# A change to a kernel

A Trainium2 kernel in raw Bass for eight cores. Each change is traced through the code before it is run; then its result is given, and at the end why.

## The inputs

From the reference program:

~~~python
D_MODEL = 1024
BATCH = 16
SEQ = 256
DEPTH = 2
DEC_BATCH = 8
DEC_SEQ = 2048
PAST_LEN = 256
EPS = 1e-6
NEG_INF = -1e30
GRID_W = 64
N_A_LAYERS = (DEPTH + 1) // 2
N_C_LAYERS = DEPTH // 2
H_A = 4
DK_A = 128
DV_A = 128
A_KEY = H_A * DK_A
A_WIDTH = H_A * DV_A
HGRN_CHUNK = 32
H_B = 8
DH_B = 64
B_WIDTH = H_B * DH_B
NA_KH = 8
NA_KW = 16
NA_COL_BLOCK = 16
NA_BAND = NA_COL_BLOCK + NA_KW
NA_N_COL_BLOCKS = GRID_W // NA_COL_BLOCK
CTX_Q_BLOCK = 128
EVEN_SPLITS = (A_KEY, A_KEY, A_KEY, A_WIDTH, A_WIDTH, B_WIDTH, B_WIDTH, B_WIDTH, B_WIDTH)
EVEN_IN = 3 * A_KEY + 2 * A_WIDTH + 4 * B_WIDTH
W_C = 1024
H_C = 8
BW_C = W_C // H_C
CONV_W = 4
RG_C = 8.0
def setup_inputs(seed: int = 0) -> dict:
    key = jax.random.key(seed)
    ks = jax.random.split(key, 24)
    def nrm(k, shape, s):
        return jax.random.normal(k, shape, jnp.float32) * s
    x_prompt = nrm(ks[0], (BATCH, SEQ, D_MODEL), 1.0)
    x_sample = nrm(ks[1], (DEC_BATCH, DEC_SEQ, D_MODEL), 1.0)
    state_hgrn = nrm(ks[2], (DEC_BATCH, N_A_LAYERS, 2, H_A, DK_A, DV_A), 0.5)
    cache_na_k = nrm(ks[3], (DEC_BATCH, N_A_LAYERS, H_B, PAST_LEN, DH_B), 1.0)
    cache_na_v = nrm(ks[4], (DEC_BATCH, N_A_LAYERS, H_B, PAST_LEN, DH_B), 1.0)
    state_rglru = nrm(ks[5], (DEC_BATCH, N_C_LAYERS, 2, W_C), 0.5)
    c = nrm(ks[6], (DEC_BATCH, D_MODEL), 1.0)
    c_ctx = nrm(ks[7], (D_MODEL,), 1.0)
    norm_gain = 1.0 + nrm(ks[8], (DEPTH, D_MODEL), 0.02)
    w_mod = nrm(ks[9], (DEPTH, D_MODEL, 3 * D_MODEL), D_MODEL ** -0.5)
    b_mod = nrm(ks[10], (DEPTH, 3 * D_MODEL), 0.02)
    w_in_even = nrm(ks[11], (N_A_LAYERS, D_MODEL, EVEN_IN), D_MODEL ** -0.5)
    w_out_even = nrm(ks[12], (N_A_LAYERS, A_WIDTH + B_WIDTH, D_MODEL), (A_WIDTH + B_WIDTH) ** -0.5)
    hgrn_lb_logits = nrm(ks[13], (2, N_A_LAYERS + 1, A_KEY), 0.5)
    hgrn_out_gain = 1.0 + nrm(ks[14], (N_A_LAYERS, H_A, DV_A), 0.02)
    na_rel_bias = nrm(ks[15], (N_A_LAYERS, H_B, 2 * NA_KH - 1, 2 * NA_KW - 1), 0.1)
    w_in_odd = nrm(ks[16], (N_C_LAYERS, D_MODEL, 2 * W_C), D_MODEL ** -0.5)
    w_out_odd = nrm(ks[17], (N_C_LAYERS, W_C, D_MODEL), W_C ** -0.5)
    conv_w = nrm(ks[18], (N_C_LAYERS, CONV_W, W_C), CONV_W ** -0.5)
    conv_b = nrm(ks[19], (N_C_LAYERS, W_C), 0.02)
    rg_gate_w = nrm(ks[20], (N_C_LAYERS, 2, 2, H_C, BW_C, BW_C), BW_C ** -0.5)
    rg_gate_b = nrm(ks[21], (N_C_LAYERS, 2, 2, W_C), 0.02)
    a_pow = jax.random.uniform(ks[22], (N_C_LAYERS, 2, W_C), jnp.float32, 0.9, 0.999)
    a_base = a_pow ** (1.0 / RG_C)
    rg_lambda = jnp.log(a_base) - jnp.log1p(-a_base)
    final_gain = 1.0 + nrm(ks[23], (D_MODEL,), 0.02)
    return {'x_prompt': x_prompt, 'x_sample': x_sample, 'state_hgrn': state_hgrn,
            'cache_na_k': cache_na_k, 'cache_na_v': cache_na_v, 'state_rglru': state_rglru,
            'c': c, 'c_ctx': c_ctx, 'norm_gain': norm_gain, 'w_mod': w_mod, 'b_mod': b_mod,
            'w_in_even': w_in_even, 'w_out_even': w_out_even, 'hgrn_lb_logits': hgrn_lb_logits,
            'hgrn_out_gain': hgrn_out_gain, 'na_rel_bias': na_rel_bias,
            'w_in_odd': w_in_odd, 'w_out_odd': w_out_odd, 'conv_w': conv_w, 'conv_b': conv_b,
            'rg_gate_w': rg_gate_w, 'rg_gate_b': rg_gate_b, 'rg_lambda': rg_lambda,
            'final_gain': final_gain}
~~~

## The kernel

This version passes the check below. Parts that the changes do not touch are left out, as marked.

~~~python
import numpy as np
import concourse.bass as bass
import concourse.mybir as mybir
from concourse.bass_utils import run_bass_kernel_spmd
F32 = mybir.dt.float32
BF16 = mybir.dt.bfloat16
AF = mybir.ActivationFunctionType
ALU = mybir.AluOpType
EPS = 1e-6
class Sig:
    def __init__(self, nc, name, book, whole):
        self.sem = nc.alloc_semaphore(name=name)
# ... lines 13 to 15 left out
    def up(self, key, by=1):
        self.n += by
        self.book[key] = self.n
        return self.sem, by
    def at(self, key):
        return self.sem, self.book[key] if self.whole else 1
# ... lines 22 to 31 left out
    def wait_ge(self, sem, value):
        k = id(sem)
        if self.seen.get(k, 0) < value:
            self.e.wait_ge(sem, value)
            self.seen[k] = value
# ... lines 37 to 42 left out
    def f32(self, n):
        n = (n + 1) // 2 * 2
        assert self.off + n <= self.n, (self.name, self.off, n, self.n)
        v = self.t[:, self.off:self.off + n]
        self.off += n
        return v
    def bf16(self, n):
        m = (n + 3) // 4 * 2
        assert self.off + m <= self.n, (self.name, self.off, m, self.n)
        v = self.t[:, self.off:self.off + m].bitcast(BF16)
        self.off += m
        return v[:, 0:n]
    def reset(self):
        self.off = 0
V_COND, V_NG, V_BMOD, V_LBL, V_OG, V_CW, V_CB, V_GB, V_LAM, V_SRG, NV = 0, 16, 32, 80, 96, 100, 132, 140, 172, 188, 204
SEQS = [(0, 2048, 0, [(0, 2048, -1)]), (2048, 512, 1, [(0, 256, 0), (256, 256, 1)])]
BANDS = [0, 8, 24, 32]
def build_once(book, whole):
    nc = bass.Bass("TRN2", target_bir_lowering=False)
    sg = Signals(nc, book, whole)
    def din(name, shape):
        return nc.dram_tensor(name, list(shape), F32, kind="ExternalInput").ap()
    def dout(name, shape):
        return nc.dram_tensor(name, list(shape), F32, kind="ExternalOutput").ap()
# ... lines 67 to 71 left out
    rows = din("rows", [128, 3072])
# ... lines 73 to 76 left out
    w_out_e = din("w_out_e", [1024, 1024])
    w_in_o = din("w_in_o", [1024, 2048])
    w_out_o = din("w_out_o", [1024, 1024])
# ... lines 80 to 84 left out
    o_rg = dout("o_rg", [2, 2, 1024])
    xres = nc.dram_tensor("xres", [2560, 1024], F32, kind="Internal").ap()
    gscr = nc.dram_tensor("gscr", [2, 128, 2048], F32, kind="Internal").ap()
    psum = nc.alloc_psum_tensor("psum", [128, 4096], F32).ap()
    banks = [psum[:, 512 * i:512 * (i + 1)] for i in range(8)]
    PA = Arena(nc, "persist", 25700)
    LA = Arena(nc, "phase", 27400)
# ... lines 92 to 96 left out
    ident_f, ones_f, masks = cst[:, 0:128], cst[:, 128:256], cst[:, 256:512].rearrange("p (d t) -> p d t", d=2)
    ident_b = PA.bf16(128)
# ... lines 99 to 111 left out
    rgfin = PA.f32(32).rearrange("p (s d c) -> p s d c", s=2, d=2)
# ... lines 113 to 123 left out
    plan = [("pre",)]
# ... lines 125 to 131 left out
    for hp in range(4):
# ... lines 133 to 146 left out
    def lay(ph):
        LA.reset()
        L = NS()
# ... lines 150 to 162 left out
        if kind == "hgrn":
# ... lines 164 to 173 left out
            L.N = [[LA.f32(128) for _ in range(9)] for _ in range(2)]
# ... lines 175 to 178 left out
            L.gs = [LA.bf16(512) for _ in range(5)]
            L.sq = LA.f32(512)
            L.rs = [LA.f32(512) for _ in range(2)]
            L.t1 = LA.f32(512)
            L.AB = [[LA.f32(64).rearrange("p (a n) -> p a n", a=2) for _ in range(2)] for _ in range(2)]
# ... lines 184 to 195 stand in the diff
            L.KcT = [LA.bf16(256) for _ in range(2)]
            L.Vc = [LA.bf16(512).rearrange("p (c h m) -> p c h m", c=2, h=2) for _ in range(2)]
            L.rd = LA.f32(512)
# ... lines 199 to 216 stand in the diff
    lays = [lay(ph) for ph in plan]
    def hg_units(h):
        return [(1, h, 0), (0, h, 1), (0, h, 0)]
# ... lines 220 to 233 left out
    def hg_place(si, d, n):
        N = 32 if si == 0 else 8
# ... lines 236 to 319 left out
    AT_KINDS = [("P", 0)] + [k for b in range(4) for k in (("C", b), ("R", 2 * b), ("R", 2 * b + 1))]
    AT_STEPS = [(hp, *k) for hp in range(4) for k in AT_KINDS]
    def at_step(hp, *k):
        return 13 * hp + AT_KINDS.index(k)
    def at_block(n):
        hp, kind, i = AT_STEPS[n]
        return 5 * hp + (0 if kind == "P" else 1 + (i if kind == "C" else i // 2))
    def at_first(n):
        return AT_STEPS[n][1] != "R"
    def at_last(n):
        return AT_STEPS[n][1] == "P" or (AT_STEPS[n][1] == "R" and AT_STEPS[n][2] % 2 == 1)
# ... lines 331 to 333 left out
        return list(range(max(a - 1, 0), min(a + 1, 7) + 1))
    def at_bias(a):
        return [(0, 256, 256), (256, 768, 256)] if a == 0 else [(0, 1024, 256), (256, 256, 256)] if a == 7 else [(0, 0, 768)]
# ... lines 337 to 357 stand in the diff
    AT_X = at_extra()
    at_turns = [x for n in range(-1, 52) for half in AT_X[n] for x in half]
    at_turn = {x: i for i, x in enumerate(at_turns)}
    at_vt = [x for x in at_turns if x[0] == "T"]
    def at_vtbuf(L, hp, b):
        return L.VT[at_vt.index(("T", hp, b)) % 2]
    def at_xbank(x):
        return banks[6 + at_turn[x] % 2]
    def at_taken(x):
        return sg["at_taken_act" if x[0] in ("G", "N", "T") else "at_taken_dve"].at(x)
# ... lines 368 to 376 left out
    def at_o(hh, a, j):
        return grid(banks[4 + hh])[:, 4 * (a % 2):4 * (a % 2) + 4, 16 * j:16 * j + 16]
    def rg_turn(c, d, b, gt):
        return 25 * c + (10 * d + 2 * b + gt if gt is not None else 20 + b)
    def rg_s(L, c, d):
        return L.a[(2 * c + 2) % 3] if d == 0 else L.u[(c + 1) % 2][1]
# ... lines 383 to 386 left out
        return 0 if i < 16 else 1
    def out_x(L, i):
# ... lines 389 to 394 stand in the diff
        def mm8(out, w, c0, n, rhs_of, last):
            for k in range(8):
                ins = pe.matmul(out, lhsT=w[:, k, c0:c0 + n], rhs=rhs_of(k), start=k == 0, stop=k == 7)
            ins.then_inc(*last)
        def turn_tile(p, i, L):
            q.wait_ge(*sg["xn"].at((p, i)))
            if i >= 4 and i % 4 == 0:
# ... lines 402 to 408 stand in the diff
                w = L.wm[cb % 2]
                q.wait_ge(*sg["silub"].at(0))
                q.wait_ge(*sg["wm_dve"].at((l, cb)))
                q.wait_ge(*sg["wm_act"].at((l, cb)))
                if cb < 4:
                    for jj in range(4):
# ... lines 415 to 417 left out
                        for k in range(8):
                            ins = pe.matmul(banks[2 + j % 2][:, 0:2], lhsT=w[:, k, jj * 128:(jj + 1) * 128], rhs=L.silub[:, k, :], start=k == 0, stop=k == 7)
                        ins.then_inc(*sg["mod_mm"].up((l, j)))
                else:
                    q.wait_ge(*sg["screp"].at(0))
                    for c in range(2):
                        if (l, cb) > (0, 4):
                            q.wait_ge(*sg["gate_bc"].at((l, 4, c) if cb == 5 else (0, 5, c)))
                        for k in range(8):
                            ins = pe.matmul(banks[c], lhsT=L.screp[:, k, c, :], rhs=w[:, k, :], start=k == 0, stop=k == 7)
# ... lines 428 to 436 left out
        def hgrn(p, L):
# ... lines 438 to 444 left out
            def V(i):
# ... lines 446 to 453 left out
            def G(si, h, b):
                wait_w(q, ("hg", h))
                mm8(turn("G", si, h, b), wslot["hg", h], 384, 128, lambda k: hTs[si][:, k, 512 * b:512 * (b + 1)], sg["hg_gmm"].up((si, h, b)))
            def Q(u, b):
# ... lines 458 to 526 left out
        def attn(p, L):
# ... lines 528 to 558 left out
            def S(n):
                hp, kind, i = AT_STEPS[n]
                QT, KT = L.QT[hp % 2], L.KT[hp % 2]
# ... lines 562 to 582 left out
                else:
                    for ci, ch in enumerate(at_chunks(i)):
                        q.wait_ge(*sg["at_taken_dve"].at(("K", hp, ch // 2)))
                        for j in range(4):
                            for hh in range(2):
# ... lines 588 to 591 left out
                                if ch == at_chunks(i)[-1] and j == 3:
                                    ins.then_inc(*sg["at_s"].up((n, hh)))
            def PV(n):
# ... lines 595 to 598 left out
                elif kind == "P":
                    q.wait_ge(*sg["at_taken_dve"].at(("V", hp, 4)))
                else:
                    for ch in at_chunks(i):
                        q.wait_ge(*sg["at_taken_dve"].at(("V", hp, ch // 2)))
                for hh in range(2):
# ... lines 605 to 611 left out
                    elif kind == "P":
                        for seg in range(2):
                            for c in range(2):
                                ins = pe.matmul(banks[4 + hh][:, 256 * seg:256 * (seg + 1)], lhsT=L.Vp[:, 2 * seg + c, hh, :], rhs=P[:, 512 * seg + 256 * c:512 * seg + 256 * (c + 1)], start=c == 0, stop=c == 1)
# ... lines 616 to 623 left out
            for n in range(52):
# ... lines 625 to 627 left out
                if n >= 1:
                    PV(n - 1)
                for x in AT_X[n][1]:
# ... lines 631 to 636 stand in the diff
                    if i >= 2:
                        q.wait_ge(*sg["out_res"].at((p, i - 2, half)))
                    for k in range(8):
                        q.wait_ge(*sg["woutg"].at((p, c, k)))
                        ins = pe.matmul(banks[2 * (i % 2) + half], lhsT=yT_all[:, k, 128 * i:128 * (i + 1)], rhs=L.woutg[c][:, k, 512 * half:512 * (half + 1)], start=k == 0, stop=k == 7)
# ... lines 642 to 647 left out
        def rg(p, L):
# ... lines 649 to 661 left out
            def gates(c, d, b):
                q.wait_ge(*sg["rg_xcb"].at((c, b // 4)))
# ... lines 664 to 682 left out
        for p, ph in enumerate(plan):
# ... lines 684 to 686 left out
    def act_program(act):
# ... lines 688 to 718 left out
        def hgrn(p, L):
# ... lines 720 to 734 left out
            def LN(u, d):
# ... lines 736 to 744 left out
                act.activation(out=dst, in_=halves(L.th[d][:, 0:64 * n], n), func=AF.Ln, scale=nhoml[:, d, u[1]:u[1] + 1],
                               bias=fbias[:, d, u[1]:u[1] + 1]).then_inc(*sg["hg_ln"].up((u, d)))
# ... lines 747 to 764 left out
            def MC(si, h, d, g):
                if d == 1 and h >= 1:
                    q.wait_ge(*sg["hg_o"].at((si, h - 1, g, 1)))
                for n in hg_blocks(d, g):
                    j = hg_place(si, d, n)
                    link = hg_link(si, h, d, j)
                    if not hg_starts(si, j):
                        if j == 0:
                            q.wait_ge(*sg["hg_Sx"].at((h, d)))
                            src = L.Sx[d]
                        else:
                            q.wait_ge(*sg["hg_N"].at((si, h, d, j - 1)))
                            src = hg_state(L, d, link - 1)
# ... lines 778 to 814 left out
        def attn(p, L):
            def X(x):
# ... lines 817 to 835 left out
                elif x[0] == "N":
# ... lines 837 to 839 left out
                    q.wait_ge(*sg["at_x"].at(x))
                    act.activation(out=L.stage[n % 2], in_=at_xbank(x), func=AF.Copy).then_inc(*sg["at_taken_act"].up(x))
            def E(n, hh):
# ... lines 843 to 845 left out
                if kind == "R":
                    w = 256 * len(at_chunks(i))
                    q.wait_ge(*sg["at_add"].at((n, hh)))
                    act.activation(out=L.P[hh][n % 2][:, 0:w], in_=L.sb[hh][:, 0:w], func=AF.Exp).then_inc(*sg["at_p"].up((n, hh)))
                else:
                    q.wait_ge(*sg["at_s"].at((n, hh)))
                    act.activation(out=L.P[hh][n % 2], in_=psum[:, 1024 * hh:1024 * (hh + 1)], func=AF.Exp).then_inc(*sg["at_p"].up((n, hh)))
            def D(n):
# ... lines 854 to 857 left out
                for hh in range(2):
                    q.wait_ge(*sg["at_pv"].at((n, hh)))
                    act.activation(out=rd[64 * hh:64 * hh + 64, :], in_=banks[4 + hh][64 - 64 * hh:128 - 64 * hh, :], func=AF.Ln).then_inc(*sg["at_ln"].up((m, hh)))
# ... lines 861 to 864 left out
            for n in range(52):
# ... lines 866 to 870 left out
                    D(n - 1)
                for x in AT_X[n][1]:
# ... lines 873 to 878 stand in the diff
                if l == 0 and i >= 5 and i % 4 == 1:
                    turned(p, 1, i // 4 - 1)
            if l == 0:
                turned(p, 1, 4)
        def rg(p, L):
            def tap(c):
                xc = L.xc[c % 2]
                for s_, cols in ((0, slice(0, 2048)), (1, slice(2048, 2560))):
                    for b in (range(4) if s_ == 0 else (4,)):
                        q.wait_ge(*sg["rg_xmm"].at((c, b)))
                    if c >= 2:
                        q.wait_ge(*sg["rg_v"].at((c - 2, 1)))
                        q.wait_ge(*sg["rg_xcb"].at((c - 2, s_)))
                    act.activation(out=xc[:, cols], in_=psum[:, cols], func=AF.Identity, scale=cw[:, 2, c:c + 1],
                                   bias=vt[:, V_CB + c:V_CB + c + 1]).then_inc(*sg["rg_tap"].up((c, s_)))
            def tanh(c, d):
                a, u = L.a[(2 * c + d) % 3], L.u[c % 2][d]
                if 2 * c + d >= 3:
                    before = 2 * c + d - 3
                    q.wait_ge(*sg["rg_scan"].at((before // 2, before % 2)))
                if c >= 1:
                    q.wait_ge(*sg["rg_mul"].at((c - 1, d)))
                if c >= 2 and d == 0:
                    q.wait_ge(*sg["rg_y"].at(c - 2))
                for b in range(5):
                    for gt, dst in ((0, a), (1, u)):
                        q.wait_ge(*sg["rg_gtmm"].at((c, d, b, gt)))
                        act.activation(out=dst[:, RG_BLOCKS[b]], in_=banks[5 + rg_turn(c, d, b, gt) % 3], func=AF.Tanh, scale=0.5,
                                       bias=gbh[:, d, gt, c:c + 1]).then_inc(*sg["rg_taken"].up((c, d, b, gt)))
            def silu(c, b):
                if b == 0 and c >= 1:
                    q.wait_ge(*sg["rg_y"].at(c - 1))
                q.wait_ge(*sg["rg_gmm"].at((c, b)))
                act.activation(out=L.gs[:, RG_BLOCKS[b]], in_=banks[5 + rg_turn(c, 0, b, None) % 3], func=AF.Silu).then_inc(*sg["rg_taken"].up((c, 0, b, None)))
            def decay(c):
                for d in range(2):
                    a = L.a[(2 * c + d) % 3]
                    q.wait_ge(*sg["rg_taken"].at((c, d, 4, 1)))
                    act.activation(out=a, in_=a, func=AF.Exp, scale=cc4[:, d, c:c + 1], bias=cc4[:, d, c:c + 1]).then_inc(*sg["rg_a"].up((c, d)))
                for d in range(2):
                    q.wait_ge(*sg["rg_a"].at((c, d)))
                    if c >= 1:
                        q.wait_ge(*(sg["rg_scan"].at((c - 1, 1)) if d == 0 else sg["rg_sum"].at(c - 1)))
                    act.activation(out=rg_s(L, c, d), in_=L.a[(2 * c + d) % 3], func=AF.Square).then_inc(*sg["rg_a2"].up((c, d)))
                for d in range(2):
                    s_ = rg_s(L, c, d)
# ... lines 925 to 945 left out
        act.activation(out=cc1, in_=cc1, func=AF.Ln, bias=1.0).then_inc(*sg["cc_sp"].up(0))
        for p, ph in enumerate(plan):
# ... lines 948 to 950 left out
    def dve_program(dve):
        q = Once(dve)
        def tt(out, in0, in1, op):
            return dve.tensor_tensor(out=out, in0=in0, in1=in1, op=op)
        def ts(out, in0, s1, op0, s2=None, op1=None):
            if op1 is None:
                return dve.tensor_scalar(out=out, in0=in0, scalar1=s1, scalar2=None, op0=op0)
            return dve.tensor_scalar(out=out, in0=in0, scalar1=s1, scalar2=s2, op0=op0, op1=op1)
        def stt(out, in0, s, in1, op0, op1):
            return dve.scalar_tensor_tensor(out=out, in0=in0, scalar=s, in1=in1, op0=op0, op1=op1)
        def scan(out, d0, d1, initial):
            return dve.tensor_tensor_scan(out=out, data0=d0, data1=d1, initial=initial, op0=ALU.mult, op1=ALU.add)
        def turned(p, l, g):
            q.wait_ge(*sg["xnT"].at((p, 4 * g + 3)))
            q.wait_ge(*sg["Amod"].at(l))
            c = out_cond(4 * g)
            for k in range(4, 8):
                ins = ts(hT_all[:, k, 512 * g:512 * (g + 1)], out_turned(k), Amod[:, l, c, k:k + 1], ALU.mult, s2=fm[:, l, k, c:c + 1], op1=ALU.add)
            ins.then_inc(*sg["hT_dve"].up((p, g)))
        def scale_rows(p, i, xt, L):
            ssq, rstd = L.stats[:, 2 * i:2 * i + 1], L.stats[:, 2 * i + 1:2 * i + 2]
# ... lines 972 to 980 stand in the diff
                if n >= 2:
                    l0, cb0 = PRE_W[n - 2][1:]
                    q.wait_ge(*(sg["mod_mm"].at((l0, 4 * cb0 + 3)) if cb0 < 4 else sg["gate_mm"].at((l0, cb0, 1))))
                q.wait_ge(*sg[f"wraw{2 * (n % 2)}"].at((p, n)))
                dve.tensor_copy(out=L.wm[cb % 2][:, 0:4, :], in_=L.raw[2 * (n % 2)]).then_inc(*sg["wm_dve"].up((l, cb)))
            def take(l, cb):
                if cb < 4:
                    for j in range(4 * cb, 4 * cb + 4):
                        q.wait_ge(*sg["mod_mm"].at((l, j)))
                        ts(fm[:, l, j, :], banks[2 + j % 2][:, 0:2], bmod[:, l, j:j + 1], ALU.add).then_inc(*sg["fm"].up((l, j)))
                    if cb == 3:
                        q.wait_ge(*sg["fm"].at((l, 15)))
                        for c in range(2):
                            ins = stt(Amod[:, l, c, :], fm[:, l, 8:16, c], 1.0, ngain[:, l, :], ALU.add, ALU.mult)
# ... lines 995 to 997 left out
                if l == 1:
                    q.wait_ge(*sg["gscr"].at(0))
                for c in range(2):
                    q.wait_ge(*sg["gate_mm"].at((l, cb, c)))
                    n0 = (cb - 4) * 512
                    tt(L.gate_bc[:, c, n0:n0 + 512], banks[c], L.rowt[:, 1024 * l + n0:1024 * l + n0 + 512], ALU.add).then_inc(*sg["gate_bc"].up((l, cb, c)))
# ... lines 1004 to 1029 left out
        def hgrn(p, L):
# ... lines 1031 to 1038 left out
            def K(u, d):
# ... lines 1040 to 1110 left out
            def CH(si, h, d, g):
                m = hg_nth["KV", si, h, d, g]
                q.wait_ge(*sg["hg_kv"].at((m, "all")))
                for n in hg_blocks(d, g):
# ... lines 1115 to 1122 left out
                    else:
                        if j == 0:
                            q.wait_ge(*sg["hg_Sx"].at((h, d)))
                            src = L.Sx[d]
                        else:
                            q.wait_ge(*sg["hg_N"].at((si, h, d, j - 1)))
                            src = hg_state(L, d, link - 1)
# ... lines 1130 to 1154 left out
        def attn(p, L):
            def X(x):
                bk = at_xbank(x)
                if x[0] in ("Q", "K"):
# ... lines 1159 to 1164 left out
                    else:
                        KT = L.KT[hp % 2][:, 1024 * b:]
# ... lines 1167 to 1200 left out
            def Y(n):
# ... lines 1202 to 1204 left out
                if m >= 1:
                    q.wait_ge(*sg["at_y"].at(m - 1))
                for hh in range(2):
                    hs = slice(64 * hh, 64 * hh + 64)
                    tt(num[hs, :], banks[4 + hh][hs, :], L.rd[hs, :], ALU.mult).then_inc(*sg["at_num"].up((m, hh)))
                q.wait_ge(*sg["at_num"].at((m, 1)))
                q.wait_ge(*sg["at_taken_act"].at(("G", hp, 4 if m % 5 == 0 else m % 5 - 1)))
                tt(yT_all[:, 4 + hp, at_cols(m)], num, L.gs[hp % 2][:, at_cols(m)], ALU.mult).then_inc(*sg["at_y"].up(m))
# ... lines 1213 to 1224 left out
        def out(p, l, L):
            def add(i):
                q.wait_ge(*sg[f"xin{i // 2 % 3}"].at((p, i // 2)))
                xt = out_x(L, i)
                for half in range(2):
                    hsl = slice(512 * half, 512 * (half + 1))
                    q.wait_ge(*sg["out_mm"].at((p, i, half)))
                    tt(xt[:, hsl], banks[2 * (i % 2) + half], xt[:, hsl], ALU.add).then_inc(*sg["out_res"].up((p, i, half)))
            def final(i):
                xt = out_x(L, i)
                ssq, rstd = L.stats[:, 2 * i:2 * i + 1], L.stats[:, 2 * i + 1:2 * i + 2]
                q.wait_ge(*sg["rms"].at((p, i)))
                dve.reciprocal(out=rstd, in_=ssq).then_inc(*sg["rstd"].up((p, i)))
                q.wait_ge(*sg["rstd"].at((p, i)))
                stt(xt, xt, rstd, L.fg, ALU.mult, ALU.mult).then_inc(*sg["y_rows"].up((p, i)))
            def scale(i):
                if l == 1:
                    final(i)
# ... lines 1243 to 1264 stand in the diff
        def rg(p, L):
            def taps(c):
                xc = L.xc[c % 2]
                for s_, (t0, T, n) in enumerate(((0, 2048, 1), (2048, 256, 2))):
                    xb = psum[:, t0:t0 + n * T].rearrange("p (s t) -> p s t", s=n)
                    xo = xc[:, t0:t0 + n * T].rearrange("p (s t) -> p s t", s=n)
                    q.wait_ge(*sg["rg_tap"].at((c, s_)))
                    for j, (o0, o1, i0, i1) in ((0, (2, T, 0, T - 2)), (1, (1, T, 0, T - 1)), (3, (0, T - 1, 1, T))):
                        if j:
                            q.wait_ge(*sg["rg_tap3"].at((c, s_, 0 if j == 1 else 1)))
                        ins = stt(xo[:, :, o0:o1], xb[:, :, i0:i1], cw[:, j, c:c + 1], xo[:, :, o0:o1], ALU.mult, ALU.add)
                        if j < 3:
                            ins.then_inc(*sg["rg_tap3"].up((c, s_, j)))
                    ins.then_inc(*sg["rg_xc"].up((c, s_)))
            def v(c, d):
                u = L.u[c % 2][d]
                q.wait_ge(*sg["rg_taken"].at((c, d, 4, 1)))
                q.wait_ge(*sg["rg_xc"].at((c, 1)))
# ... lines 1283 to 1288 stand in the diff
                    if d == 0:
                        ins = scan(u[:, sl], a[:, sl], u[:, sl], init)
# ... lines 1291 to 1296 stand in the diff
                tt(yT_all[:, c, :], L.u[c % 2][0], L.gs, ALU.mult).then_inc(*sg["rg_y"].up(c))
            taps(0)
            for c in range(8):
# ... lines 1300 to 1305 stand in the diff
                    taps(c + 1)
                if c >= 1:
# ... lines 1308 to 1313 stand in the diff
        dve.tensor_copy(out=ident_b, in_=ident_f).then_inc(*sg["cbf"].up(0))
        q.wait_ge(*sg["vt"].at(0))
        tt(lb, lbl[:, :, 0, :], lbl[:, :, 1, :], ALU.subtract).then_inc(*sg["lb_diff"].up(0))
        q.wait_ge(*sg["lb"].at(0))
        ts(oml, lb, -1.0, ALU.mult, s2=1.0, op1=ALU.add).then_inc(*sg["oml"].up(0))
        q.wait_ge(*sg["oml"].at(0))
        ts(homl, oml, 0.5, ALU.mult, s2=1e-30, op1=ALU.max).then_inc(*sg["homl"].up(0))
        ts(nhoml, oml, -0.5, ALU.mult).then_inc(*sg["homl"].up(1))
        ts(fbias, lb, 1.2e-7, ALU.max).then_inc(*sg["homl"].up(2))
        q.wait_ge(*sg["homl"].at(2))
        dve.reciprocal(out=rhoml, in_=homl).then_inc(*sg["hconst"].up(0))
        tt(fbias, fbias, nhoml, ALU.subtract).then_inc(*sg["hconst"].up(1))
        q.wait_ge(*sg["cc_sp"].at(0))
        ts(cc4, cc1, -4.0, ALU.mult)
        ts(gbh, gb, 0.5, ALU.mult)
        for p, ph in enumerate(plan):
            stages[ph[0]](p, *ph[1:], lays[p])
            dve.drain().then_inc(*sg["phase_end"].up(("dve", p)))
            dve.wait_ge(sg["phase_end"].sem, 5 * (p + 1))
    def pool_program(pool):
        q = Once(pool)
        nextw = [0]
        def load_w(n):
            wid, first, last, src, parts = wuses[n]
            nextw[0] = n + 1
            for c0, m, off in parts:
                pool.dma_start(out=wbuf[n % 2][:, :, off:off + m], in_=src[:, :, c0:c0 + m]).then_inc(*sg[f"w{n % 2}"].up(wid, 16))
# ... lines 1341 to 1344 left out
        def nothing(p, *a):
            pass
        def attn(p, L):
            def cached(hp):
                if hp >= 2:
                    q.wait_ge(*sg["at_x"].at(("KC", hp - 2)))
                    q.wait_ge(*sg["at_pv"].at((at_step(hp - 2, "C", 3), 1)))
# ... lines 1352 to 1358 left out
            pool.memset(L.Vc[1], 1.0).then_inc(*sg["at_ones"].up(1))
            cached(0)
            pool.memset(L.Vp, 1.0)
# ... lines 1362 to 1371 stand in the diff
            for d in range(2):
                pool.memset(L.c[d], 0.0).then_inc(*sg["hg_zero0"].up(d))
            for a in range(2):
# ... lines 1375 to 1378 left out
            q.wait_ge(*sg["hg_vmm"].at([x for x in hg_turns if x[0] == "V"][-1][1]))
# ... lines 1380 to 1386 left out
        def rg(p, L):
# ... lines 1388 to 1391 left out
            def cast(c):
                for s_, cols in ((0, slice(0, 2048)), (1, slice(2048, 2560))):
                    q.wait_ge(*sg["rg_xc"].at((c, s_)))
# ... lines 1395 to 1413 stand in the diff
            for c in range(8):
                if c + 2 < 8:
                    if c >= 2:
                        q.wait_ge(*sg["rg_gmm"].at((c - 2, 4)))
# ... lines 1418 to 1432 stand in the diff
                load_w(nextw[0])
            stages[ph[0]](p, *ph[1:], lays[p])
            pool.drain().then_inc(*sg["phase_end"].up(("pool", p)))
            pool.wait_ge(sg["phase_end"].sem, 5 * (p + 1))
    def sp_program(sp):
        q = Once(sp)
        def pre(p, L):
            sp.dma_start(out=L.rowt, in_=rows[:, 0:2048]).then_inc(*sg["rowt"].up(0, 16))
            for x in PRE_STEPS:
                if x[0] == "X":
                    jp = x[1]
                    if jp >= 2:
                        q.wait_ge(*sg["xn"].at((p, 2 * jp - 3)))
                    sp.dma_start(out=L.xin[jp % 2], in_=xall[256 * jp:256 * (jp + 1), :].rearrange("(j p) n -> p j n", p=128)).then_inc(*sg[f"xin{jp % 2}"].up((p, jp), 16))
                    continue
                l, cb = x[1:]
                n = PRE_W.index(x)
                src = w_mod[l].rearrange("(k p) n -> p k n", p=128)
                for half, done in ((0, "wm_dve"), (1, "wm_act")):
# ... lines 1452 to 1454 left out
                    sp.dma_start(out=L.raw[r], in_=src[:, 4 * half:4 * half + 4, cb * 512:(cb + 1) * 512]).then_inc(*sg[f"wraw{r}"].up((p, n), 16))
                if (l, cb) == (1, 1):
                    for c in range(2):
                        q.wait_ge(*sg["gate_bc"].at((0, 5, c)))
                    sp.dma_start(out=gscr[0], in_=L.gate_bc.rearrange("p c n -> p (c n)")).then_inc(*sg["gscr"].up(0, 16))
            for c in range(2):
                q.wait_ge(*sg["gate_bc"].at((1, 5, c)))
            sp.dma_start(out=gscr[1], in_=L.gate_bc.rearrange("p c n -> p (c n)")).then_inc(*sg["gscr"].up(1, 16))
            q.wait_ge(*sg["gscr"].at(1))
        def hgrn(p, L):
            for h in range(4):
                for d in range(2):
                    if h >= 1:
                        q.wait_ge(*sg["hg_Sx"].at((h - 1, d)))
                    sp.dma_start(out=L.Sin[d], in_=st_h[d, h]).then_inc(*sg[f"S_in{d}"].up(h, 16))
                for d, seg in ((1, 1), (1, 0), (0, 0), (0, 1)):
                    q.wait_ge(*sg["hg_fin"].at((h, d, seg)))
                    sp.dma_start(out=o_sh[seg, d, h], in_=L.Sout[d][seg]).then_inc(*sg[f"o_sh{d}{seg}"].up(h, 16))
# ... lines 1473 to 1475 left out
        def attn(p, L):
            for hp in range(4):
                if hp >= 2:
                    q.wait_ge(*sg["at_add"].at((at_step(hp - 2, "R", 7), 1)))
                sp.dma_start(out=L.bias[hp % 2], in_=pm[:, hp * 2560:(hp + 1) * 2560].rearrange("p (h q) -> p h q", h=2)).then_inc(*sg[f"bias{hp % 2}"].up(hp, 16))
            for n in range(8):
                which, i = n // 4, n % 4
                q.wait_ge(*sg["at_taken_act"].at(("N", which, i)))
                sp.dma_start(out=(o_k, o_v)[which][i // 2, :, (i % 2) * 128:(i % 2 + 1) * 128, :].rearrange("h t d -> t h d"),
                             in_=L.stage[n % 2].rearrange("p (h d) -> p h d", d=64)).then_inc(*sg[f"okv{n % 2}"].up((p, n), 16))
            for j in range(2):
                q.wait_ge(*sg[f"okv{j}"].at((p, 6 + j)))
# ... lines 1488 to 1494 stand in the diff
                    if l == 0:
                        q.wait_ge(*sg["xn"].at((p, 2 * jp - 5)))
# ... lines 1497 to 1518 stand in the diff
                else:
                    q.wait_ge(*sg["out_res"].at((p, 2 * jp + 1, 1)))
                sp.dma_start(out=dst[256 * jp:256 * (jp + 1), :].rearrange("(j p) n -> p j n", p=128), in_=L.xin[jp % 3]).then_inc(*sg[f"xst{jp % 3}"].up((l, jp), 16))
                if jp + 3 < 10:
                    load(jp + 3)
# ... lines 1524 to 1530 stand in the diff
        for p, ph in enumerate(plan):
            stages[ph[0]](p, *ph[1:], lays[p])
            sp.drain().then_inc(*sg["phase_end"].up(("sp", p)))
            sp.wait_ge(sg["phase_end"].sem, 5 * (p + 1))
        sp.wait_ge(*sg["o_rg"].at(0))
# ... lines 1536 to 1586 left out
def kernel(x_prompt, x_sample, state_hgrn, cache_na_k, cache_na_v, state_rglru, c, c_ctx, norm_gain,
# ... lines 1588 to 1595 left out
    rows = np.empty((128, 3072), np.float32)
# ... lines 1597 to 1623 left out
    R = res.results
# ... lines 1625 to 1633 left out
~~~

## The check

Each version is built for the chip and then run in the instruction-level simulator with its race detector on. The run must end, and the outputs must be finite and agree with the reference within bounds. A version can fail by a data race, a semaphore race, a deadlock, NaN or inf, wrong values, a read of memory that it has not written, or a refusal by the build. The simulator fills memory that was never written with NaN and refuses most reads of bytes that still belong to an earlier tile. The race detector takes semaphore waits and drains, with what follows from them, as order. Queue order serves between TensorE's matmuls and transposes, except in the row-tile case below; on another engine it does not order a compute instruction's write after an earlier compute instruction's read, whatever the distance. It also counts as data races, when nothing orders them, two engines on one PSUM bank and 32-partition quadrant, reads included; two matmuls from different row tiles of one tiling mode into one bank and quadrant; and two Pool instructions in which different Q7 cores both read or both write the same 16 partitions, the cores being counted from each operand's start partition. A wait on an engine's compute instruction covers its earlier compute instructions. Most reads of SBUF or PSUM bytes last written under another tensor's name are refused, padding included.

## Change 1, to the kernel above

~~~diff
--- before.py
+++ after.py
@@ -184,12 +184,13 @@
             L.dec = [[LA.f32(32) for _ in range(2)] for _ in range(2)]
             L.BH = [LA.f32(2) for _ in range(2)]
         if kind == "attn":
-            L.QT, L.gs = ([LA.bf16(2560) for _ in range(2)] for _ in range(2))
-            L.KT = [LA.bf16(4608) for _ in range(2)]
+            L.QT, L.gs, L.KT, L.bias = ([None, None] for _ in range(4))
+            for n in range(2):
+                L.QT[n], L.gs[n], L.KT[n] = LA.bf16(2560), LA.bf16(2560), LA.bf16(4608)
+                L.bias[n] = LA.f32(2 * 1280).rearrange("p (h q) -> p h q", h=2)
             L.VT = [LA.bf16(1024) for _ in range(2)]
             L.Vb = LA.bf16(8 * 4 * 256).rearrange("p (a j h m) -> p a j h m", a=8, j=4, h=2)
             L.Vp = LA.bf16(4 * 256).rearrange("p (i h m) -> p i h m", i=4, h=2)
-            L.bias = [LA.f32(2 * 1280).rearrange("p (h q) -> p h q", h=2) for _ in range(2)]
             L.sb = [LA.f32(768) for _ in range(2)]
             L.P = [[LA.bf16(1024) for _ in range(2)] for _ in range(2)]
             L.kc = [LA.bf16(256).rearrange("p (c m) -> p c m", c=2) for _ in range(2)]
@@ -199,18 +200,22 @@
             L.num = LA.f32(512)
             L.stage = [LA.f32(512) for _ in range(2)]
         if kind == "out":
+            L.gate = LA.f32(2048).rearrange("p (c n) -> p c n", c=2)
+            L.raw = [LA.f32(1024) for _ in range(8)]
             L.woutg = [LA.bf16(8 * 1024).rearrange("p (k n) -> p k n", k=8) for _ in range(2)]
-            L.raw = [LA.f32(1024) for _ in range(4)]
-            L.gate = LA.f32(2048).rearrange("p (c n) -> p c n", c=2)
             L.xin = [LA.f32(2048).rearrange("p (j n) -> p j n", j=2) for _ in range(3)]
-            L.fg = LA.f32(1024)
             L.junk = LA.bf16(1024)
-            L.xn = [LA.bf16(1024) for _ in range(8)]
             L.stats = LA.f32(40)
+            if ph[1] == 0:
+                L.xn = [LA.bf16(1024) for _ in range(4)]
+            else:
+                L.fg = LA.f32(1024)
+                L.fin = LA.f32(128)
         if kind == "rg":
             L.xc = [LA.f32(2560) for _ in range(2)]
+            L.u = [[LA.f32(2560) for _ in range(2)] for _ in range(2)]
             L.a = [LA.f32(2560) for _ in range(3)]
-            L.u = [[LA.f32(2560) for _ in range(2)] for _ in range(2)]
+            L.xc[1], L.u[0][0] = L.u[0][0], L.xc[1]
             L.xcb, L.gs = LA.bf16(2560), LA.bf16(2560)
             L.gw = [LA.bf16(512).rearrange("p (n j) -> p n j", j=128) for _ in range(2)]
         return L
@@ -337,21 +342,20 @@
     def at_vfree(hp, b):
         return at_step(hp, "P", 0) if b == 4 else at_step(hp, "R", min(2 * b + 2, 7))
     def at_extra():
-        first = [("KC", 0), ("Q", 0, 4), ("K", 0, 4), ("T", 0, 4)] + [("G", 0, b) for b in range(2)] + [("V", 0, 4)] + [("G", 0, b) for b in range(2, 5)]
-        for b in range(2):
-            first += [("T", 0, b), ("Q", 0, b), ("K", 0, b), ("V", 0, b)]
-        first += [("Q", 0, 2), ("K", 0, 2), ("Q", 0, 3), ("K", 0, 3), ("T", 0, 2)]
+        first = [("Q", 0, 4), ("K", 0, 4), ("T", 0, 4), ("Q", 0, 0), ("K", 0, 0), ("V", 0, 4), ("T", 0, 0), ("KC", 0), ("K", 0, 1), ("V", 0, 0), ("T", 0, 1)]
+        first += [("G", 0, b) for b in range(5)] + [("V", 0, 1)]
         out = {-1: (first, [])}
         for hp in range(4):
-            rows = [([("V", hp, 2)], [("T", hp, 3)])]
+            Q, K, T, V = ([(w, hp, b) for b in range(5)] for w in "QKTV")
+            rows = [([Q[1]], [T[2]]), ([K[2]], [Q[2]]), ([V[2]], [T[3]]), ([K[3]], [Q[3]])]
+            own = V[3]
             if hp < 3:
                 G, Q, K, T, V = ([(w, hp + 1, b) for b in range(5)] for w in "GQKTV")
-                rows += [([("V", hp, 3)], [Q[0]]), ([T[4]], [K[0]]), ([V[4]], [G[0]]), ([G[1]], [G[2]]), ([G[3]], [G[4]]), ([T[0]], [Q[1]]),
-                         ([V[0]], [K[1]]), ([Q[2]], [K[2]]), ([T[1]], [Q[3]]), ([V[1]], [K[3]]), ([Q[4]], [K[4]]), ([T[2]], [("KC", hp + 1)])]
+                rows += [([own], [Q[4]]), ([K[4]], [T[4]]), ([Q[0]], [K[0]]), ([V[4]], [T[0]]), ([("KC", hp + 1)], [K[1]]), ([V[0]], [T[1]]),
+                         ([], G), ([], []), ([V[1]], [])]
             else:
                 N = [("N", w, i) for w in range(2) for i in range(4)]
-                rows += [([("V", hp, 3)], [N[0]]), ([], [N[1]]), ([], [N[2]]), ([], [N[3]]), ([], []), ([], []), ([], []),
-                         ([], [N[4]]), ([], [N[5]]), ([], [N[6]]), ([], [N[7]]), ([], [])]
+                rows += [([own], [])] + [([], [n]) for n in N]
             for s_, r in enumerate(rows):
                 out[13 * hp + s_] = r
         return out
@@ -389,6 +393,11 @@
         return L.xin[i // 2 % 3][:, i % 2, :]
     def out_turned(k):
         return banks[4 + k // 2].bitcast(BF16)[:, 512 * (k % 2):512 * (k % 2 + 1)]
+    def load_gate(e, l):
+        e.dma_start(out=lays[plan.index(("out", l))].gate.rearrange("p c n -> p (c n)"), in_=gscr[l]).then_inc(*sg["gate_t"].up(l, 16))
+    def load_wout(e, l, k):
+        src = (w_out_e, w_out_o)[l]
+        e.dma_start(out=lays[plan.index(("out", l))].raw[k], in_=src[k * 128:(k + 1) * 128, :]).then_inc(*sg[f"wraw{k}"].up(("out", l, k), 16))
     RG_BLOCKS = [slice(512 * b, 512 * (b + 1)) for b in range(5)]
     def pe_program(pe):
         q = Once(pe)
@@ -402,7 +411,7 @@
                 q.wait_ge(*sg["hT_act"].at((p, i // 4 - 1)))
                 q.wait_ge(*sg["hT_dve"].at((p, i // 4 - 1)))
             for k in range(8):
-                ins = pe.transpose(out=out_turned(k)[:, 128 * (i % 4):128 * (i % 4 + 1)], in_=L.xn[i % 8][:, 128 * k:128 * (k + 1)], identity=ident_b)
+                ins = pe.transpose(out=out_turned(k)[:, 128 * (i % 4):128 * (i % 4 + 1)], in_=L.xn[i % len(L.xn)][:, 128 * k:128 * (k + 1)], identity=ident_b)
             ins.then_inc(*sg["xnT"].up((p, i)))
         def pre(p, L):
             def W(l, cb):
@@ -631,6 +640,8 @@
                     X(x)
             PV(51)
         def out(p, l, L):
+            if l == 1:
+                pe.transpose(out=banks[4][0:32, 0:128], in_=rgfin.rearrange("p s d c -> p (s d c)"), identity=ident_f).then_inc(*sg["rg_turned"].up(0))
             for i in range(20):
                 c = out_cond(i)
                 for half in range(2):
@@ -873,6 +884,9 @@
                     X(x)
             D(51)
         def out(p, l, L):
+            if l == 1:
+                q.wait_ge(*sg["rg_turned"].at(0))
+                act.activation(out=L.fin[0:32, :], in_=banks[4][0:32, 0:128], func=AF.Copy).then_inc(*sg["rg_last"].up(0))
             for i in range(20):
                 q.wait_ge(*sg["out_res"].at((p, i, 1)))
                 rms(p, i, out_x(L, i), L.junk, L.stats[:, 2 * i:2 * i + 1])
@@ -972,9 +986,9 @@
             q.wait_ge(*sg["rms"].at((p, i)))
             dve.reciprocal(out=rstd, in_=ssq).then_inc(*sg["rstd"].up((p, i)))
             q.wait_ge(*sg["rstd"].at((p, i)))
-            if i >= 8:
-                q.wait_ge(*sg["xnT"].at((p, i - 8)))
-            ts(L.xn[i % 8], xt, rstd, ALU.mult).then_inc(*sg["xn"].up((p, i)))
+            if i >= len(L.xn):
+                q.wait_ge(*sg["xnT"].at((p, i - len(L.xn))))
+            ts(L.xn[i % len(L.xn)], xt, rstd, ALU.mult).then_inc(*sg["xn"].up((p, i)))
         def pre(p, L):
             def cast(l, cb):
                 n = PRE_W.index(("W", l, cb))
@@ -1243,22 +1257,21 @@
                 else:
                     scale_rows(p, i, out_x(L, i), L)
             def gated(c, k):
-                q.wait_ge(*sg[f"wraw{k % 4}"].at((p, k)))
-                tt(L.woutg[c][:, k, :], L.raw[k % 4], L.gate[:, c, :], ALU.mult).then_inc(*sg["woutg"].up((p, c, k)))
-            q.wait_ge(*sg["gate_t"].at(p))
-            for c, ks in ((0, range(4)), (1, range(4)), (0, range(4, 8))):
-                for k in ks:
-                    gated(c, k)
+                q.wait_ge(*sg[f"wraw{k}"].at(("out", l, k)))
+                tt(L.woutg[c][:, k, :], L.raw[k], L.gate[:, c, :], ALU.mult).then_inc(*sg["woutg"].up((p, c, k)))
+            q.wait_ge(*sg["gate_t"].at(l))
+            for k in range(8):
+                gated(0, k)
             if l == 1:
                 q.wait_ge(*sg["fg"].at(p))
             for i in range(20):
                 add(i)
                 if i >= 1:
                     scale(i - 1)
-                if 2 <= i < 6:
-                    gated(1, i + 2)
-                if l == 0 and i >= 6 and i % 4 == 2:
+                if l == 0 and i >= 5 and i % 4 == 1:
                     turned(p, 1, i // 4 - 1)
+                if i in (2, 3, 4, 6, 7, 8, 10, 11):
+                    gated(1, (2, 3, 4, 6, 7, 8, 10, 11).index(i))
             scale(19)
             if l == 0:
                 turned(p, 1, 4)
@@ -1283,6 +1296,9 @@
                 stt(u, u, 1.0, L.xc[c % 2], ALU.add, ALU.mult).then_inc(*sg["rg_v"].up((c, d)))
             def scans(c, d):
                 a, u = L.a[(2 * c + d) % 3], L.u[c % 2][d]
+                q.wait_ge(*sg["rg_v"].at((c, d)))
+                q.wait_ge(*sg["rg_s"].at((c, d)))
+                tt(u, u, rg_s(L, c, d), ALU.mult).then_inc(*sg["rg_mul"].up((c, d)))
                 q.wait_ge(*sg["rg_mul"].at((c, d)))
                 for t0, T, init in ((0, 2048, srg[:, d, c:c + 1]), (2048, 256, 0.0), (2304, 256, 0.0)):
                     sl = slice(t0, t0 + T)
@@ -1291,6 +1307,14 @@
                     else:
                         ins = scan(u[:, sl][:, ::-1], a[:, sl][:, ::-1], u[:, sl][:, ::-1], init)
                 ins.then_inc(*sg["rg_scan"].up((c, d)))
+            def total(c):
+                for d in range(2):
+                    q.wait_ge(*sg["rg_scan"].at((c, d)))
+                    last = L.u[c % 2][d][:, 2048:2560].rearrange("p (s t) -> p s t", s=2)[:, :, 255 if d == 0 else 0]
+                    ins = dve.tensor_copy(out=rgfin[:, :, d, c], in_=last)
+                ins.then_inc(*sg["rg_fin"].up(c))
+                q.wait_ge(*sg["rg_fin"].at(c))
+                tt(L.u[c % 2][0], L.u[c % 2][0], L.u[c % 2][1], ALU.add).then_inc(*sg["rg_sum"].up(c))
             def y(c):
                 q.wait_ge(*sg["rg_sum"].at(c))
                 q.wait_ge(*sg["rg_taken"].at((c, 0, 4, None)))
@@ -1300,6 +1324,7 @@
                 if c >= 1:
                     scans(c - 1, 0)
                     scans(c - 1, 1)
+                    total(c - 1)
                 v(c, 0)
                 v(c, 1)
                 if c + 1 < 8:
@@ -1308,6 +1333,7 @@
                     y(c - 1)
             scans(7, 0)
             scans(7, 1)
+            total(7)
             y(7)
         stages = dict(pre=pre, hgrn=hgrn, attn=attn, out=out, rg=rg)
         q.wait_ge(*sg["cst"].at(0))
@@ -1362,10 +1388,17 @@
             pool.memset(L.Vb, 1.0).then_inc(*sg["at_ones"].up("V"))
             cached(1)
             for hp in range(4):
-                q.wait_ge(*sg["at_x"].at(("T", hp, 3)))
+                q.wait_ge(*sg["at_x"].at(("Q", hp, 3)))
                 load_w(worder[[("at", 2), ("at", 3), ("kv", 0), ("kv", 1)][hp]])
                 if hp < 2:
                     cached(hp + 2)
+                if hp == 2:
+                    q.wait_ge(*sg["at_s"].at((at_step(2, "R", 7), 1)))
+                    q.wait_ge(*sg["at_add"].at((at_step(2, "R", 7), 1)))
+                    q.wait_ge(*sg["at_y"].at(14))
+                    load_gate(pool, 0)
+                    for k in range(5):
+                        load_wout(pool, 0, k)
             q.wait_ge(*sg["at_x"].at(("N", 0, 3)))
             load_w(worder["rg", 0])
         def hgrn(p, L):
@@ -1395,19 +1428,6 @@
                     if c >= 1:
                         q.wait_ge(*sg["rg_gtmm"].at((c - 1, 1, 4, 1)))
                     pool.tensor_copy(out=L.xcb[:, cols], in_=L.xc[c % 2][:, cols]).then_inc(*sg["rg_xcb"].up((c, s_)))
-            def mul(c, d):
-                u = L.u[c % 2][d]
-                q.wait_ge(*sg["rg_v"].at((c, d)))
-                q.wait_ge(*sg["rg_s"].at((c, d)))
-                pool.tensor_tensor(out=u, in0=u, in1=rg_s(L, c, d), op=ALU.mult).then_inc(*sg["rg_mul"].up((c, d)))
-            def total(c):
-                for d in range(2):
-                    q.wait_ge(*sg["rg_scan"].at((c, d)))
-                    last = L.u[c % 2][d][:, 2048:2560].rearrange("p (s t) -> p s t", s=2)[:, :, 255 if d == 0 else 0]
-                    ins = pool.tensor_copy(out=rgfin[:, :, d, c], in_=last)
-                ins.then_inc(*sg["rg_fin"].up(c))
-                q.wait_ge(*sg["rg_fin"].at(c))
-                pool.tensor_tensor(out=L.u[c % 2][0], in0=L.u[c % 2][0], in1=L.u[c % 2][1], op=ALU.add).then_inc(*sg["rg_sum"].up(c))
             gates(0)
             gates(1)
             cast(0)
@@ -1418,15 +1438,8 @@
                     load_w(worder["rg", c + 2])
                 if c >= 1 and c + 1 < 8:
                     gates(c + 1)
-                if c >= 1:
-                    mul(c - 1, 0)
-                    mul(c - 1, 1)
-                    total(c - 1)
                 if c + 1 < 8:
                     cast(c + 1)
-            mul(7, 0)
-            mul(7, 1)
-            total(7)
         stages = dict(pre=pre, hgrn=hgrn, attn=attn, out=nothing, rg=rg)
         for p, ph in enumerate(plan):
             while nextw[0] < len(wuses) and (nextw[0] < 2 or wuses[nextw[0] - 2][2] < p) and p >= 1:
@@ -1488,7 +1501,6 @@
         def out(p, l, L):
             src = xall if l == 0 else xres
             dst = xres if l == 0 else y_all
-            wsrc = w_out_e if l == 0 else w_out_o
             def load(jp):
                 if jp >= 3:
                     q.wait_ge(*sg[f"xst{jp % 3}"].at((l, jp - 3)))
@@ -1497,22 +1509,16 @@
                 if l == 1:
                     q.wait_ge(*sg[f"xst{jp % 3}"].at((0, jp)))
                 sp.dma_start(out=L.xin[jp % 3], in_=src[256 * jp:256 * (jp + 1), :].rearrange("(j p) n -> p j n", p=128)).then_inc(*sg[f"xin{jp % 3}"].up((p, jp), 16))
-            sp.dma_start(out=L.gate.rearrange("p c n -> p (c n)"), in_=gscr[l]).then_inc(*sg["gate_t"].up(p, 16))
-            for k in range(8):
-                if k >= 4:
-                    q.wait_ge(*sg["woutg"].at((p, 1, k - 4)))
-                sp.dma_start(out=L.raw[k % 4], in_=wsrc[k * 128:(k + 1) * 128, :]).then_inc(*sg[f"wraw{k % 4}"].up((p, k), 16))
-                if k == 3:
-                    load(0)
+            for k in range(5 if l == 0 else 3, 8):
+                load_wout(sp, l, k)
+            load(0)
             if l == 1:
                 sp.dma_start(out=L.fg, in_=rows[:, 2048:3072]).then_inc(*sg["fg"].up(p, 16))
             load(1)
             load(2)
             if l == 1:
-                for s_ in range(2):
-                    for d in range(2):
-                        sp.dma_start(out=o_rg[s_, d].rearrange("(c p o) -> p c o", p=128, o=1), in_=rgfin[:, s_, d, :].unsqueeze(2),
-                                     allow_slow_non_contiguous=True).then_inc(*sg["o_rg"].up(0, 16))
+                q.wait_ge(*sg["rg_last"].at(0))
+                sp.dma_start(out=o_rg.rearrange("s d (c p) -> (s d c) p", p=128), in_=L.fin[0:32, :]).then_inc(*sg["o_rg"].up(0, 16))
             for jp in range(10):
                 if l == 1:
                     q.wait_ge(*sg["y_rows"].at((p, 2 * jp + 1)))
@@ -1524,7 +1530,12 @@
             for jp in range(7, 10):
                 q.wait_ge(*sg[f"xst{jp % 3}"].at((l, jp)))
         def rg(p, L):
-            pass
+            q.wait_ge(*sg["rg_v"].at((6, 1)))
+            q.wait_ge(*sg["rg_xcb"].at((6, 1)))
+            q.wait_ge(*sg["rg_y"].at(6))
+            load_gate(sp, 1)
+            for k in range(3):
+                load_wout(sp, 1, k)
         stages = dict(pre=pre, hgrn=hgrn, attn=attn, out=out, rg=rg)
         sp.dma_start(out=cst, in_=consts).then_inc(*sg["cst"].up(0, 16))
         sp.dma_start(out=vt, in_=vecs).then_inc(*sg["vt"].up(0, 16))
~~~

### Trace

1. The diff in order.
   - Attn layout: QT, gs, KT and bias grouped per parity.
   - Out layout: gate and eight raw buffers first, four xn (l=0), or fg and the new fin (l=1).
   - Rg layout: u before a, with xc[1] and u[0][0] exchanged.
   - `at_extra`: new order of projections.
   - `load_gate` and `load_wout`: new helpers on gate_t and wraw0..7, called from Pool and SP.
   - PE and ACT, out l=1: rgfin transposed into bank 4 and copied to fin.
   - DVE: xn ring of four, weight gating reordered, `mul` and `total` of rg taken from Pool.
   - Pool attn: early loads for out 0. SP rg: early loads for out 1. SP out: the remaining loads, and one o_rg store.

2. Space, in fp32 columns of the 27400-column arena. Out: gate 2048, raw 8192, woutg 8192, xin 6144, junk 512, stats 40, which is 25128. With xn (4 × 512) it is 27176, in bytes 108704 against 109600. With fg and fin it is 26280. Both fit. Attn and rg only reorder what they held.

3. Does the early load for out 0 overwrite live attn data? Gate plus raw 0 to 4 cover columns 0 to 7168. Attn's parity-0 group is QT 0–1280, gs to 2560, KT to 4864, bias to 7424, used last by hp=2. Pool waits for `at_s` and `at_add` of step (2,"R",7) and for `at_y` of 14. These close QT/KT, bias and gs; block 14 is 5·2+4, the last of hp=2. hp=3 uses parity 1. The data is clear of readers.

4. Early load for out 1: columns 0 to 5120, which are xc[0] and, after the exchange, u[0][0] at 2560–5120. Chunk 7 uses xc[1] and u[1]. Waits on `rg_v` (6,1), `rg_xcb` (6,1) and `rg_y` 6 cover the last readers of both. gscr was finished in pre, where SP waits for `gscr` 1.

5. `at_extra` by hand. hp<3 gives 4+9=13 rows; hp=3 gives 4+1+8=13. T order is 4,0,1,2,3 with two VT slots: T1 follows V4, T2 follows V0, T3 follows V1, the next T4 (row 5) follows V2 (row 2), and the next T0 (row 7) follows V3 (row 4). Q1 at row 0 precedes C1 at step 4; K2 at row 1 precedes R3 at step 6; V0 at row 9 follows R2 at step 5. Q(hp,3) is the last projection of the hp, so the new `load_w` wait suits the weight slot. No cycle shows here; the full body of X is left out.

6. DVE out l=0 with four xn. At i=9, `scale(8)` needs xnT 4, whose transposes need hT_dve of group 0. `turned(0)` ran at i=5, after `scale(4)`, and needs xnT 3. At i=9 `turned(1)` needs xnT 7. This progresses. The gated c=1 weights are finished by i=11, and c=1 starts at tile 16.

7. Rg moves: `mul` runs on DVE inside `scans` after rg_v and rg_s, and waits for itself before the scan. `total` waits for both scans, then rg_fin, before its sum. `decay` still waits on rg_sum and rg_scan of c−1. The order on DVE is scans(c−1), total, v, taps, y. No line removed here held another buffer alone.

8. rgfin transpose: fp32 [128,32] against ident_f gives [32,128] in bank 4, which out 1 does not otherwise use, since `turned` is called only for l=0. ACT writes fin before the store, which waits on rg_last. The row order (s d c) agrees with the destination. Legal.

9. Now the counting of the shared semaphores. `up` does `self.n += by` and `self.book[key] = self.n`, so a key's wait value is the running total in the order in which the Python code calls `up`. Each engine's program is one function that runs through all phases (`for p, ph in enumerate(plan)`), so one engine's calls for the whole kernel come before another's. A total is therefore right only where one engine raises the semaphore, or where trace order equals time order. The passing code separates names such as `hT_act` and `hT_dve`, and phase_end bypasses the book with `5 * (p + 1)`.

10. Which engines raise wraw0? SP in pre: `sg[f"wraw{r}"].up((p, n), 16)`. Now Pool in attn: `load_wout(pool, 0, k)` for k 0 to 4. And SP in rg: `load_wout(sp, 1, k)`. Time order is SP pre, Pool, SP rg. Before the diff only SP raised it. Is there a trace order that gives right totals?

11. Pool traced before SP: key ("out",0,0) gets 16, and pre's first load (n=0) gets 32. In pre, DVE's `cast` waits `wraw0` at (p,0), thus ≥ 32, while SP's first load brings 16. The next load of raw[0] is n=2. The line holding its wait on the cast of n=0 (1452–1454) is left out; the loop names `wm_dve` as its guard. PE also needs wm_dve for the first weight, so pre cannot end, and Pool cannot reach its attn load. The run stops.

12. SP traced before Pool: pre's totals are right, say N. Then ("out",1,0) gets N+16 and ("out",0,0) gets N+32. In out 0, DVE's `gated(0, 0)` waits for N+32. By then at most pre's N and Pool's 16 have arrived, making N+16. The missing 16 come from SP's rg phase, which begins only after every engine has passed phase_end of out 0, DVE included. That is a cycle. gate_t fails likewise: key 1 gets 16 and key 0 gets 32, but one load has come.

13. Can left-out lines rescue this? Lines 13–15 finish the `Sig` constructor, and the trace order and two builds lie in 1536–1586. Printed `up` and `at` take no engine and no phase, so either order of the two functions gives a wrong total. A correction of the book elsewhere is not shown.

14. Weighing: spaces, overlays and schedule close. The wait values of wraw0 (and gate_t in one order) do not, and the stop is met on every schedule, in pre or at the latest where DVE starts out 0. No bad data is read beforehand, since the waits are too high, not too low. The forecast is a hang.

Verdict before the run: it deadlocks (chance of passing: 9 in 100).

### Result

The version deadlocked.

~~~text
DeadlockException: Deadlock detected!
simulate(): machine quiescent with 5 timeline(s) still parked — deadlock:
  Core 0: DVE waits for PL, PL waits for DVE.
  Core 0: DVE is stuck at I-10476 (EventSemaphore, just before kernel.py:999): wraw0 (Sem210) is 16 and must be >= 32. PL I-13700 (DMACopy, kernel.py:400) would add 16, but comes 83 instructions after I-13617, where PL is stuck; 6 more instructions would add to it.
  Core 0: PL is stuck at I-13617 (EventSemaphore, just before kernel.py:1366): fm (Sem105) is 0 and must be >= 16. DVE I-10481 (TensorScalarPtr, kernel.py:971) would add 1, but comes 5 instructions after I-10476, where DVE is stuck; 31 more instructions would add to it.
  Core 0: ACT is stuck at I-7764 (EventSemaphore, just before kernel.py:718): wraw1 (Sem164) is 16 and must be >= 32. PL I-13701 (DMACopy, kernel.py:400) would add 16, but comes 84 instructions after I-13617, where PL is stuck; 6 more instructions would add to it.
  Core 0: PE is stuck at I-48 (EventSemaphore, just before kernel.py:428): wm_dve (Sem102) is 0 and must be >= 1. DVE I-10477 (TensorCopy, kernel.py:999) would add 1, but comes 1 instruction after I-10476, where DVE is stuck; 11 more instructions would add to it.
  Core 0: SP is stuck at I-13792 (EventSemaphore, just before kernel.py:1468): wm_dve (Sem102) is 0 and must be >= 1. DVE I-10477 (TensorCopy, kernel.py:999) would add 1, but comes 1 instruction after I-10476, where DVE is stuck; 11 more instructions would add to it.
~~~

## Trying a fix

Steps 10 and 11 found this fault. DVE before line 999 and ACT before 718 require 32 of wraw0 and wraw1 but have SP's 16; PL's DMACopy lies behind I-13617. Pool's `load_wout` therefore needs semaphores outside pre's wraw0..3; wraw4, with one shared key, serves without allocating another.

~~~diff
--- before.py
+++ after.py
@@ -396,7 +396,10 @@
     def load_gate(e, l):
         e.dma_start(out=lays[plan.index(("out", l))].gate.rearrange("p c n -> p (c n)"), in_=gscr[l]).then_inc(*sg["gate_t"].up(l, 16))
+    def wout_slot(l, k):
+        return 4 if l == 0 and k < 4 else k
     def load_wout(e, l, k):
         src = (w_out_e, w_out_o)[l]
-        e.dma_start(out=lays[plan.index(("out", l))].raw[k], in_=src[k * 128:(k + 1) * 128, :]).then_inc(*sg[f"wraw{k}"].up(("out", l, k), 16))
+        n = wout_slot(l, k)
+        e.dma_start(out=lays[plan.index(("out", l))].raw[k], in_=src[k * 128:(k + 1) * 128, :]).then_inc(*sg[f"wraw{n}"].up(("out", l, n), 16))
     RG_BLOCKS = [slice(512 * b, 512 * (b + 1)) for b in range(5)]
     def pe_program(pe):
@@ -1258,5 +1261,6 @@
                     scale_rows(p, i, out_x(L, i), L)
             def gated(c, k):
-                q.wait_ge(*sg[f"wraw{k}"].at(("out", l, k)))
+                n = wout_slot(l, k)
+                q.wait_ge(*sg[f"wraw{n}"].at(("out", l, n)))
                 tt(L.woutg[c][:, k, :], L.raw[k], L.gate[:, c, :], ALU.mult).then_inc(*sg["woutg"].up((p, c, k)))
             q.wait_ge(*sg["gate_t"].at(l))
~~~

Pool's five loads bring wraw4 to 80, and every reader waits for all 80, so no partial count is trusted. SP's later load brings 96. wraw0..3 and wraw5..7 have SP alone; gate_t goes 16, then 32 in both orders. No semaphore is added. The risk is a second fault in the attn schedule, the early overlays or the rg moves, which the hang in pre hid. Chance of passing: 70 in 100.

The patched version stopped with an error in the simulator.

~~~text
RuntimeError: Attempt to update semaphore #219 gate_t but it's being used by a software dma
~~~

### A second try, on top of the first

The stop in pre is gone: the first cause was right, but its patch fell short and, like the change, let two kinds of DMA raise one semaphore. `load_gate(pool, 0)` raises `gate_t` by a software DMA, then SP's `load_gate(sp, 1)` updates the same #219, which the simulator refuses. The order of totals, 16 then 32, is not the matter. The same slip stands in wraw4: Pool raises it by 80 for out 0, and SP raises it for `("out", 1, 4)`. A repair can give Pool's six early loads a semaphore that only Pool's DMAs raise, and leave gate_t and every wraw to SP. One semaphore under one key suffices: its total is 6 · 16 = 96, and DVE waits for all of it before it reads the gate or raw 0 to 4.

~~~diff
--- before.py
+++ after.py
@@ -394,12 +394,15 @@
     def out_turned(k):
         return banks[4 + k // 2].bitcast(BF16)[:, 512 * (k % 2):512 * (k % 2 + 1)]
+    def gate_sig(l):
+        return (sg["out_pool"], 0) if l == 0 else (sg["gate_t"], l)
+    def wout_sig(l, k):
+        return (sg["out_pool"], 0) if l == 0 and k < 5 else (sg[f"wraw{k}"], ("out", l, k))
     def load_gate(e, l):
-        e.dma_start(out=lays[plan.index(("out", l))].gate.rearrange("p c n -> p (c n)"), in_=gscr[l]).then_inc(*sg["gate_t"].up(l, 16))
-    def wout_slot(l, k):
-        return 4 if l == 0 and k < 4 else k
+        s, key = gate_sig(l)
+        e.dma_start(out=lays[plan.index(("out", l))].gate.rearrange("p c n -> p (c n)"), in_=gscr[l]).then_inc(*s.up(key, 16))
     def load_wout(e, l, k):
         src = (w_out_e, w_out_o)[l]
-        n = wout_slot(l, k)
-        e.dma_start(out=lays[plan.index(("out", l))].raw[k], in_=src[k * 128:(k + 1) * 128, :]).then_inc(*sg[f"wraw{n}"].up(("out", l, n), 16))
+        s, key = wout_sig(l, k)
+        e.dma_start(out=lays[plan.index(("out", l))].raw[k], in_=src[k * 128:(k + 1) * 128, :]).then_inc(*s.up(key, 16))
     RG_BLOCKS = [slice(512 * b, 512 * (b + 1)) for b in range(5)]
     def pe_program(pe):
@@ -1261,8 +1264,9 @@
                     scale_rows(p, i, out_x(L, i), L)
             def gated(c, k):
-                n = wout_slot(l, k)
-                q.wait_ge(*sg[f"wraw{n}"].at(("out", l, n)))
+                s, key = wout_sig(l, k)
+                q.wait_ge(*s.at(key))
                 tt(L.woutg[c][:, k, :], L.raw[k], L.gate[:, c, :], ALU.mult).then_inc(*sg["woutg"].up((p, c, k)))
-            q.wait_ge(*sg["gate_t"].at(l))
+            s, key = gate_sig(l)
+            q.wait_ge(*s.at(key))
             for k in range(8):
                 gated(0, k)
~~~

Pool alone raises out_pool, to 96, and SP alone raises gate_t and wraw0..7, each in its own time order, so both the totals and the kind of DMA agree. SP's update of gate_t stands in rg, so attn and out 0 very likely ran in the last try. One more semaphore is taken. Left are a race or wrong value in rg or out 1, or one reported only at the end. Chance of passing: 80 in 100.

The patched version passed the check.

The pass confirms the separation of Pool's and SP's counts; the patched version was not run on a chip. The patch cures both faults and keeps Pool's early loads. It gives up the separate waits: the first `gated(0, k)` now waits for the gate and all five early weights. No run tested the gate_t and wraw4 splits apart. No printed place is left where Pool's and SP's loads share a name.

## Why change 1 failed

The rule is in the code: `up` does `self.n += by` and `self.book[key] = self.n`, so a wait value is a running total in trace order. The trace left the order of the programs open. PL's instruction numbers lie below SP's, and the first cast wants Pool's increment besides SP's own, so Pool was traced first though SP loads first in time. In the earlier passing kernel only SP raised wraw, so trace order equalled time order.

The second run showed another rule: the simulator does not let another engine's update reach a semaphore that a software DMA uses. Loads issued by Pool are software DMAs, those issued by SP are not, as the Trainium skill's page on DMA has it. With Pool first, gate_t had totals that matched time order, and that was still not enough.

A chip would hang as well on the first fault: the wait values are in the instructions, and the Trainium skill's page on hangs lists unsatisfiable semaphore waits. The second fault is shown only as a refusal by the simulator; no run shows what a chip would do with a semaphore shared in that way.

The trace in hindsight. The forecast was right. Steps 9 to 11 decided it: shared running totals, Pool traced first, `wraw0` wanted at 32 with 16 arrived. The result matches step 11.

Step 12's branch, SP first, was not the order met, so its stop at gate_t did not arise. gate_t failed later for another reason: step 9 asks whether the totals are right, and that question does not cover a semaphore shared by a software DMA and another engine. Step 11 left open the line of SP's wait on `wm_dve`; the message shows SP stuck there. Step 5 leaned on the left-out body of X; the patched version keeps that schedule and passed the check.

To carry over. When a load moves to another engine in a kernel whose wait values are running totals taken while the programs are traced, check for each semaphore name whether a second engine now raises it, and compare trace order with time order. Even where these agree, give the software DMAs of Pool a semaphore that no other engine raises.
